# A change to a kernel

A Trainium2 kernel in Tile. Each change is traced through the code before it is run; then its result is given, and at the end why.

## The inputs

From the reference program:

~~~python
D_MODEL = 1024
BATCH = 1
SEQ = 256
DEPTH = 1
EPS = 1e-6
CONV_WIDTH = 4
MIX_WIDTH = 2 * D_MODEL
ATT_HEAD_DIM = 64
ATT_WIDTH = MIX_WIDTH // 4
ATT_HEADS = ATT_WIDTH // ATT_HEAD_DIM
Q_BLOCK = 128
SSD_HEAD_DIM = 64
SSD_WIDTH = MIX_WIDTH // 2
SSD_HEADS = SSD_WIDTH // SSD_HEAD_DIM
SSD_GROUPS = 2
SSD_STATE = 128
SSD_CHUNK = 128
SSD_CONV_DIM = SSD_WIDTH + 2 * SSD_GROUPS * SSD_STATE
DT_MIN = 0.001
DT_MAX = 0.1
LRU_WIDTH = MIX_WIDTH // 4
LRU_BLOCKS = 8
LRU_BLOCK_DIM = LRU_WIDTH // LRU_BLOCKS
LRU_C = 8.0
IN_SIZES = (ATT_WIDTH, ATT_WIDTH, ATT_WIDTH, ATT_WIDTH, ATT_HEADS,
            SSD_WIDTH, SSD_CONV_DIM, SSD_HEADS,
            LRU_WIDTH, LRU_WIDTH)
D_IN = sum(IN_SIZES)
DEPTH_2 = 2
MIX_WIDTH_2 = D_MODEL // 2
RET_HEAD_DIM = 128
RET_HEADS = MIX_WIDTH_2 // RET_HEAD_DIM
RET_CHUNK = 128
ROPE_BASE = 10000.0
RWKV_HEAD_DIM = 64
RWKV_HEADS = MIX_WIDTH_2 // RWKV_HEAD_DIM
DECAY_LORA = 64
AAA_LORA = 64
GATE_LORA = 128
CONV_WIDTH_2 = 3
N_GROUPS = 4
def setup_inputs(seed=0):
    out = dict(first_inputs(seed))
    for name, value in second_inputs(seed + 1).items():
        if name != "x":
            out[name + "_2"] = value
    return out
def setup_inputs(seed=0):
    import zlib
    import numpy as np
    out = dict(_drawn_inputs(seed))
    spreads = {}
    factors = {'q_norm_g': 7.177,
     'k_norm_g': 8.0,
     'ssd_conv_b': 2.712,
     'lru_b_a': 8.0,
     'lru_b_x': 8.0,
     'norm1_g_2': 4.027,
     'norm2_g_2': 4.43,
     'final_norm_g_2': 25.321,
     'b_ada_2': 3.425,
     'b_gate_2': 8.0,
     'ret_gn_g_2': 31.384,
     'rwkv_w_lora_2': 2.986,
     'rwkv_k_k_2': 200.0,
     'rwkv_k_a_2': 5.444,
     'rwkv_gn_g_2': 200.0,
     'b_router_group_2': 31.305,
     'b_router_expert_2': 21.041,
     'rwkv_w0_2': 3.062}
    for name, (base, spread) in spreads.items():
        noise = np.random.default_rng([zlib.crc32(name.encode()), seed]).standard_normal(out[name].shape)
        drawn = base * np.exp(spread * noise) if base else spread * noise
        out[name] = jnp.asarray(drawn.astype(out[name].dtype))
    for name, factor in factors.items():
        out[name] = (out[name] * factor).astype(out[name].dtype)
    return out
~~~

## The kernel

This version passes the check below. Parts that the changes do not touch are left out, as marked.

~~~python
import math
from contextlib import ExitStack
import numpy as np
import concourse.bass as bass
import concourse.tile as tile
from concourse import mybir
from concourse._compat import with_exitstack
F = mybir.dt.float32
I32 = mybir.dt.int32
AF = mybir.ActivationFunctionType
OP = mybir.AluOpType
AX = mybir.AxisListType
PSUM = bass.MemoryType.PSUM
D = 1024
NEG = -1.0e30
def _cols(v):
    v = np.asarray(v)
    return np.ascontiguousarray(v.reshape(-1, 128).T)
def _chunk(w):
    kp, n = w.shape
    return w.reshape(kp // 128, 128, n).transpose(1, 0, 2).reshape(128, -1)
def _rows(v):
    return np.broadcast_to(np.asarray(v).reshape(1, -1), (128, np.asarray(v).size))
class _Pack:
    def __init__(self):
        self.parts, self.at, self.n = [], {}, 0
    def add(self, name, a):
        a = np.asarray(a, np.float32) if not isinstance(a, np.ndarray) else a
        assert a.shape[0] == 128 and a.dtype == np.float32, (name, a.shape, a.dtype)
        self.at[name] = (self.n, a.shape[1])
        self.parts.append(a)
        self.n += a.shape[1]
    def done(self):
        return np.ascontiguousarray(np.concatenate(self.parts, axis=1))
def _at_rows(pairs, n=128):
    a = np.zeros((128, pairs[0][1].shape[-1] if pairs[0][1].ndim > 1 else 1), np.float32)
    for r, v in pairs:
        v = v.reshape(-1, a.shape[1])
        a[r:r + v.shape[0]] = v
    return a
def _constants():
# ... lines 42 to 55 left out
    c.add("inv", np.tile(inv, 2).reshape(128, 1))
# ... lines 57 to 83 left out
def _layout(inp):
# ... lines 85 to 91 left out
    k.add("qg", np.tile(g("q_norm_g")[0], 2).reshape(128, 1))
    k.add("kg", np.tile(g("k_norm_g")[0], 2).reshape(128, 1))
# ... lines 94 to 128 left out
    for l in range(2):
        G = lambda n: np.asarray(inp[n + "_2"])[l]
# ... lines 131 to 167 left out
FR = mybir.dt.float32r
COLS, FCOLS = 52784, 10240
AHEAD = 16
BANKS = {"mm": 4, "sm": 2, "acc": 2}
class Act:
    def __init__(self, f, hi=None, lo=None, own=()):
        self.f, self.hi, self.lo, self.own = f, hi, lo, own
class Dry:
    shape = ()
    def __getattr__(self, name):
        return self
    def __call__(self, *a, **k):
        return self
    def __getitem__(self, k):
        return self
    def __iter__(self):
        return iter(())
    def __enter__(self):
        return self
    def __exit__(self, *a):
        return False
class Plan:
    CHUNK = 4096
    def __init__(self, *rooms):
        self.rooms, self.items, self.chunks, self.windows = rooms, [], [], []
    def settle(self, end):
        self.end = end
        for it in self.items + self.chunks:
            it[2] = end if it[2] is None else it[2]
        first = {}
        for turn in range(400):
            k = self.place(first)
            if k is None:
                self.early()
                return
            first[k] = first.get(k, 0) + 1
        raise MemoryError("no plan")
    def place(self, first):
        every = self.items + self.chunks
        at, self.placed = [0] * len(every), [{}, {}]
# ... lines 208 to 230 left out
        self.at = at
# ... lines 232 to 237 left out
        for c, (n, use, drop, _) in enumerate(self.chunks):
# ... lines 239 to 257 left out
class Memory:
    def __init__(self, plan, tiles=None, fetch=None):
        self.plan, self.tiles, self.fetch = plan, tiles, fetch
        self.now, self.made, self.started, self.live, self.rings, self.got = 0, 0, 0, {}, {}, 0
        self.step()
    def step(self):
        self.now += 1
        while self.tiles is not None and self.started < len(self.plan.starts) and self.plan.starts[self.started] <= self.now:
            part, at = self.plan.at[len(self.plan.items) + self.started]
            self.fetch(self.started, self.tiles[part][:, at:at + Plan.CHUNK])
            self.started += 1
    def new(self, *sh, p=128, part=0):
        n = math.prod(sh)
        self.step()
        if self.tiles is None:
            self.plan.items.append([-(-n // 8) * 8, self.now, None, part])
            t = Dry()
        else:
            a = self.plan.at[self.made]
            t = self.tiles[part][0:p, a:a + n]
            if len(sh) > 1:
                names = "abcde"[:len(sh)]
                t = t.rearrange(f"p ({' '.join(names)}) -> p {' '.join(names)}", **{names[i]: sh[i] for i in range(1, len(sh))})
        self.live[id(t)] = (t, self.made)
        self.made += 1
        return t
    def free(self, *ts):
        self.step()
        for t in ts:
            _, k = self.live.pop(id(t))
            if self.tiles is None:
                self.plan.items[k][2] = self.now
    def chunk(self):
        self.step()
        if self.tiles is None:
            self.plan.chunks.append([Plan.CHUNK, self.now, None, 0])
        self.got += 1
        return self.got - 1
    def drop(self, k):
        self.step()
        if self.tiles is None:
            self.plan.chunks[k][2] = self.now
    def turn(self, key, *sh, bufs=2, p=128, part=0):
        if (key, sh) not in self.rings:
            self.rings[key, sh] = [[self.new(*sh, p=p, part=part) for _ in range(bufs)], -1]
        r = self.rings[key, sh]
        r[1] = (r[1] + 1) % bufs
        return r[0][r[1]]
    def done(self, *keys):
        for k in [k for k in self.rings if k[0] in keys]:
            self.free(*self.rings.pop(k)[0])
class Kernel:
    def __init__(self, ctx, tc, ap, out, cat, pat):
        self.ctx, self.tc, self.nc = ctx, tc, tc.nc
        self.ap, self.out, self.cat = ap, out, cat
        self.pat, self.lat = pat
        self.csts = {}
    def C(self, name, i=0, n=None):
        for pack, at in self.cat.items():
            if name in at and pack in self.csts:
                o, w = at[name]
                return self.csts[pack][:, o + i:o + i + (w if n is None else n)]
        raise KeyError(name)
    def P(self, name, i=0, n=1):
        o, w = self.pat[name]
        return self.pk[:, o + i:o + i + n]
    def L(self, l, name, i=0, n=1):
        o, w = self.lat[name]
        return self.lk[l][:, o + i:o + i + n]
    def load(self, src, engine=None):
        t = self.m.new(src.shape[-1])
        (engine or self.nc.gpsimd).dma_start(t, src)
        return t
# ... lines 331 to 349 left out
    def start(self, n, t):
        key = self.keys[n]
        src = self.ap[key[0]]
        for i in key[1:]:
            src = src[i]
        parts = 4 if key[0] == "wed" and key[2] == 31 else 1
        n_ = Plan.CHUNK // parts
        for i in range(parts):
            self.nc.sync.dma_start(t[:, i * n_:(i + 1) * n_], src[:, i * n_:(i + 1) * n_])
        self.chunks[n] = t
    def get(self, *key, k=8, hold=False):
        self.drop()
        while self.keys[self.m.got][0] == "ada" and key[0] != "ada":
            self.ada(*self.keys[self.m.got][1:])
            self.drop()
        n = self.m.chunk()
        assert self.keys[n] == key, (self.keys[n], key)
        v = (Dry() if self.m.tiles is None else self.chunks.pop(n)).rearrange("p (k n) -> p k n", k=k)
        if hold:
            self.held[id(v)] = (v, n)
        else:
            self.cur = n
        return v
    def drop(self, v=None):
        if v is not None:
            self.m.drop(self.held.pop(id(v))[1])
        elif self.cur is not None:
            self.m.drop(self.cur)
            self.cur = None
    def run(self, plan, dry):
        nc, tc, ctx, ap = self.nc, self.tc, self.ctx, self.ap
        pool = lambda name, **k: Dry() if dry else ctx.enter_context(tc.tile_pool(name=name, **k))
        self.small = pool("small", bufs=2)
        self.ps = pool("ps", bufs=1, space=PSUM)
        self.keys, self.chunks, self.cur, self.held, self.side = self.order(), {}, None, {}, []
        self.pool = pool
        self.m = m = Memory(plan, None if dry else [pool("memory", bufs=1).tile([128, COLS - FCOLS], F, name="memory"), None], self.start)
# ... lines 387 to 392 left out
        self.csts["cst"] = self.load(ap["cst"], nc.sync)
        self.ident = self.C("ident")
        self.pk = self.load(ap["pk"], nc.sync)
        self.csts["cst1"] = self.load(ap["cst1"], nc.sync)
        self.wfd = self.load(ap["wfd"], nc.sync)
        self.prep()
        plan.begin = m.now
        self.block1()
        for l in range(2):
            self.front(l)
            self.moe(l)
        V, o, rs, s = nc.vector, self.o, self.inv_rms(), slice(512, D)
        V.tensor_scalar(o[:, 0], o[:, 0], rs[:, 0:1], None, op0=OP.mult)
        nc.scalar.activation(o[:, 1, 0:512], o[:, 1, 0:512], AF.Copy, scale=rs[:, 1:2])
        V.scalar_tensor_tensor(o[:, 1, s], self.x[:, 1, s], rs[:, 1:2], self.fg[:, s], op0=OP.mult, op1=OP.mult)
        for t in range(2):
            nc.sync.dma_start(self.out.rearrange("b (t p) d -> p (b t) d", p=128)[:, t], o[:, t])
    def first(self):
        return self.tc.high_priority()
    def turn_part(self, spare):
        m = self.m
        m.step()
        if m.tiles is None:
            if spare:
                m.plan.windows.append([m.now + 1, None])
            elif m.plan.windows:
                m.plan.windows[-1][1] = m.now
            return
        if m.tiles[1] is not None:
            self.part.close()
        self.part = ExitStack()
        name = "spare" if spare else "parts"
        m.tiles[1] = self.part.enter_context(self.tc.tile_pool(name=name, bufs=1)).tile([128, FCOLS], F if spare else FR, name=name)
    @property
    def mm(self):
        return self.nc.tensor.matmul
    def psb(self, tag="sm", name="pst"):
        return self.ps.tile([128, 512], F, tag=tag, bufs=BANKS[tag], name=name)
    def split(self, f, n=4):
        hi, lo = self.m.new(n, 256, part=1), self.m.new(n, 256, part=1)
        for s in (slice(i, i + 4) for i in range(0, n, 4)):
            self.nc.scalar.activation(hi[:, s], f[:, s], AF.Copy)
            self.nc.vector.tensor_tensor(lo[:, s], f[:, s], hi[:, s].bitcast(F), op=OP.subtract)
        return Act(f, hi, lo, (hi, lo))
    def unit(self, src, a, n=1024):
        hi, lo = [self.m.turn(m, 1024, bufs=2, part=1)[:, 0:n].rearrange("p (a b) -> p a b", a=a) for m in ("whi", "wlo")]
        with self.first():
            self.nc.scalar.activation(hi, src, AF.Copy)
            self.nc.vector.tensor_tensor(lo, src, hi.bitcast(F), op=OP.subtract)
        self.flush()
        return hi, lo
    def mm3(self, jobs, left):
        for out, w, a, start, _ in jobs:
            for n in range(2):
                self.mm(out, *((w[0], a[n]) if left else (a[n], w[0])), start and n == 0, False)
        for out, w, a, _, stop in jobs:
            self.mm(out, *((w[1], a[0]) if left else (a[0], w[1])), False, stop)
    def fm_pair(self, w, act, m, K=8):
        p = self.psb("mm").rearrange("p (m t) -> p m t", m=2)
        u = None
        for i in range(2):
            if K == 8:
                u, o = self.unit(w[:, :, (m + i) * 128:(m + i + 1) * 128], 8), 0
            else:
                u, o = u or self.unit(w[:, :, m * 128:(m + 2) * 128], 4), i * 128
            self.mm3([(p[:, i, :], [v[:, k, o:o + 128] for v in u], (act.hi[:, k, :], act.lo[:, k, :]), k == 0, k == K - 1) for k in range(K)], True)
        return p
    def tm(self, w, act):
        pp = [self.psb("mm") for _ in range(2)]
        ts = [slice(t * 128, (t + 1) * 128) for t in range(2)]
        for q in range(4):
            u = self.unit(w[:, 2 * q:2 * q + 2, :], 2)
            self.mm3([(pp[t], [v[:, k % 2, :] for v in u], (act.hi[:, k, ts[t]], act.lo[:, k, ts[t]]), k == 0, k == 7)
                      for t in range(2) for k in (2 * q, 2 * q + 1)], False)
        return pp
    def tm_out(self, w, act, accs, first, last):
        ts = [slice(t * 128, (t + 1) * 128) for t in range(2)]
        for k in range(4):
            u = self.unit(w[:, k:k + 1, :], 1)
            end = last and k == 3
            jobs = [(accs[t][h], [v[:, 0, h * 512:(h + 1) * 512] for v in u], (act.hi[:, k, ts[t]], act.lo[:, k, ts[t]]),
                     first and k == 0, end) for t in range(2) for h in range(2)]
            for some in (jobs[0:2], jobs[2:4]) if end else (jobs,):
                self.mm3(some, False)
    def rsqrt(self, out, in_, scale, eps, tmp):
        self.nc.vector.tensor_scalar(tmp, in_, scale, eps, op0=OP.mult, op1=OP.add)
        self.newton(out, tmp)
    def newton(self, out, v):
        V = self.nc.vector
        y = self.small.tile(list(out.shape), F, name="rsy")
        w = self.small.tile(list(out.shape), F, name="rsw")
        V.tensor_scalar(w.bitcast(I32), v.bitcast(I32), 1, None, op0=OP.logical_shift_right)
        V.tensor_scalar(y.bitcast(I32), w.bitcast(I32), -1, 0x5F3759DF, op0=OP.mult, op1=OP.add)
        V.tensor_scalar(v, v, -0.5, None, op0=OP.mult)
        for n in range(3):
            V.tensor_tensor(w, y, y, op=OP.mult)
            V.tensor_tensor(w, w, v, op=OP.mult)
            V.scalar_tensor_tensor(out if n == 2 else y, w, 1.5, y, op0=OP.add, op1=OP.mult)
    def squares(self, t, h):
        if (t, h) == (0, 0):
            self.ss = self.small.tile([128, 2, 2], F, name="ss")
        sq = self.m.turn("sq", 512)
        self.nc.scalar.activation(sq, self.x[:, t, h * 512:(h + 1) * 512], AF.Square, scale=D ** -0.5, accum_out=self.ss[:, t, h:h + 1])
    def add_x(self, accs, last=False):
        for t in range(2):
            for h in range(2):
                s = slice(h * 512, (h + 1) * 512)
                v = self.x[:, t, s]
                self.nc.vector.tensor_tensor(v, v, accs[t][h], op=OP.add)
                self.squares(t, h)
                if last and (t, h) != (1, 1):
                    self.nc.gpsimd.tensor_tensor(self.o[:, t, s], v, self.fg[:, s], op=OP.mult)
    def last_gain(self):
        self.fg = self.m.new(D)
        for h in range(2):
            p = self.psb("mm")
            for j in range(4):
                self.mm(p[:, j * 128:(j + 1) * 128], self.L(1, "fg", 4 * h + j).to_broadcast([128, 128]), self.ident, True, True)
            self.nc.scalar.activation(self.fg[:, h * 512:(h + 1) * 512], p, AF.Copy)
    def inv_rms(self):
        rs, v = [self.small.tile([128, 2], F, name=n) for n in ("rs", "ms")]
        self.nc.vector.scalar_tensor_tensor(v, self.ss[:, :, 0], 1e-6, self.ss[:, :, 1], op0=OP.add, op1=OP.add)
        self.newton(rs, v)
        self.m.done("sq")
        return rs
    def scale_x(self, xn, rs):
        self.nc.vector.tensor_scalar(xn[:, 0], self.x[:, 0], rs[:, 0:1], None, op0=OP.mult)
        self.nc.scalar.activation(xn[:, 1], self.x[:, 1], AF.Copy, scale=rs[:, 1:2])
    def flip(self, v, by8, use):
        for k in range(0, 8, 2):
            p = self.psb("mm").rearrange("p (k t) -> p k t", k=2)
            for t in range(2):
                for i in range(2):
                    self.nc.tensor.transpose(p[:, i, t * 128:(t + 1) * 128], v[:, t, k + i::8] if by8 else v[:, t, (k + i) * 128:(k + i + 1) * 128], self.ident)
            use(k, p)
    def norm_T(self, gain, shift=None):
        nc, m = self.nc, self.m
        V, A = nc.vector, nc.scalar
        xn = m.new(2, D)
        self.scale_x(xn, self.inv_rms())
        hi, lo = m.new(8, 256, part=1), m.new(8, 256, part=1)
        def on_act(out, in_, k):
            if shift is None:
                A.activation(out, in_, AF.Copy, scale=gain(k))
            else:
                A.activation(out, in_, AF.Identity, scale=gain(k), bias=shift(k))
        def on_dve(out, in_, k):
            V.tensor_scalar(out, in_, gain(k), 0.0 if shift is None else shift(k), op0=OP.mult, op1=OP.add)
        def use(k, p):
            f = m.turn("nf", 2, 256)
            for i in range(2):
                on_act(hi[:, k + i, :], p[:, i, :], k + i)
                on_dve(f[:, i], p[:, i, :], k + i)
            V.tensor_tensor(lo[:, k:k + 2], f, hi[:, k:k + 2].bitcast(F), op=OP.subtract)
        self.flip(xn, False, use)
        m.done("nf")
        m.free(xn)
        return Act(None, hi, lo, (hi, lo))
    @staticmethod
    def weave(chain, dense):
        for n in chain:
            for _ in range(1 if n is None else n):
                next(dense, None)
    def block1(self):
        nc, tc, ap, C, P = self.nc, self.tc, self.ap, self.C, self.P
        V, A, T = nc.vector, nc.scalar, nc.tensor
        mem = self.m
# ... lines 560 to 587 left out
        fac = self.small.tile([48, 1], F, name="fac")
        A.activation(fac, P("alog")[0:48], AF.Exp)
        V.tensor_scalar(val, sp, fac, -1.0, op0=OP.mult, op1=OP.mult)
        CS, RS = big(256), big(256)
# ... lines 592 to 595 left out
        ini = self.small.tile([48, 1], F, name="ini")
# ... lines 597 to 612 left out
        def conv(p, raw, out, j, wn, bn, nt):
            V.memset(raw[:, 0:3], 0.0)
            A.activation(raw[:, 3:259], p, AF.Copy)
            A.activation(out, p, AF.Identity, scale=P(wn, 3 * nt + j), bias=P(bn, j))
            for i in range(3):
                V.scalar_tensor_tensor(out, raw[:, i:i + 256], P(wn, i * nt + j), out, op0=OP.mult, op1=OP.add)
# ... lines 619 to 638 left out
        def silu(out, p):
            sg = e2("sg")
            A.activation(sg, p, AF.Sigmoid)
            V.tensor_tensor(out, sg, p, op=OP.mult)
        def turned(which, gcol, sc, qn):
            for t in range(2):
                p = self.psb().rearrange("p (j t) -> p j t", j=4)
                for j in range(4):
                    T.transpose(p[:, j, :], qn[t][:, j * 128:(j + 1) * 128], self.ident)
                V.tensor_scalar(qkv[which][:, :, t * 128:(t + 1) * 128], p, P(gcol), sc, op0=OP.mult, op1=OP.mult)
        def proj():
            last = None
            for which, gcol, sc in ((4, "qg", 0.125), (5, "kg", 1.0)):
# ... lines 652 to 654 left out
                for t in range(2):
                    qs, sq = e2("qs", bufs=4), e2("sq")
                    qn.append(qs)
                    st8 = self.small.tile([128, 8], F, name="st8")
                    tm8 = self.small.tile([128, 8], F, name="tm8")
# ... lines 660 to 680 left out
        def gates():
# ... lines 682 to 690 left out
            for g in range(2):
                w = self.get("w1", 8 + g)
                pp = self.tm(w, act)
                for t in range(2):
# ... lines 695 to 697 left out
                    s1_ = self.small.tile([128, 1], F, name="gss")
                    t1_ = self.small.tile([128, 1], F, name="gst")
# ... lines 700 to 724 left out
        def lru():
            nl = [self.small.tile([128, 4], F, name=f"nl{i}", bufs=1) for i in range(6)]
# ... lines 727 to 761 left out
        def ssd():
# ... lines 763 to 767 left out
            CB = big(4, 128)
# ... lines 769 to 800 left out
            for g in range(2):
                pys = [self.psb("acc", name="pys") for _ in range(2)]
                for e4 in range(2):
                    h0 = 8 * g + 4 * e4
                    R = e2("Rm", 4, 256)
# ... lines 806 to 825 left out
        def attention():
# ... lines 827 to 831 left out
            for t in range(2):
                n, S = t + 1, 128 * (t + 1)
                for jj in range(2):
                    lg, PT = e2("lg", 4, 256)[:, :, 0:S], e2("PT", 4, 2, 128)
                    mx = self.small.tile([128, 4], F, name="mx")
                    sm = self.small.tile([128, 4], F, name="sm")
# ... lines 838 to 851 left out
                    for h0 in range(0, 4, 4 // n):
                        p = self.psb()
                        pv = p.rearrange("p (h s q) -> p h s q", h=4 // n, s=n)
                        for i in range(4 // n):
                            for s in range(n):
                                T.transpose(pv[:, i, s, :], lg[:, h0 + i, s * 128:(s + 1) * 128], self.ident)
                        if h0:
                            V.tensor_copy(PT[:, h0:h0 + 4 // n, 0:n, :], pv)
# ... lines 860 to 873 left out
        for _ in d:
# ... lines 875 to 878 left out
        for _ in d:
# ... lines 880 to 882 left out
        accs = [[self.psb("mm", name="po") for _ in range(2)] for _ in range(2)]
        for n, f in enumerate((hl, z[0], z[1])):
            m = self.split(f)
            self.tm_out(self.get("wo1", n, k=4), m, accs, n == 0, False)
            mem.free(f, *m.own)
        V.tensor_tensor(ya, ya, z[2], op=OP.mult)
        ma = big()
        for h in range(2):
            p = self.psb().rearrange("p (j t) -> p j t", j=2)
            for i in range(2):
                for t in range(2):
                    T.transpose(p[:, i, t * 128:(t + 1) * 128], ya[:, t, (2 * h + i) * 128:(2 * h + i + 1) * 128], self.ident)
            A.activation(ma[:, 2 * h:2 * h + 2, :], p, AF.Copy)
        m = self.split(ma)
        self.tm_out(self.get("wo1", 3, k=4), m, accs, False, True)
        mem.free(ya, z[2], ma, *m.own)
        mem.done("whi", "wlo")
        mem.free(tok, self.pk, self.csts.pop("cst1"))
        self.add_x(accs)
    def prep(self):
        nc = self.nc
        self.lk, self.mod, self.rows = [], [], []
        for l in range(2):
            self.lk.append(self.load(self.ap["lk"][l], nc.sync))
            self.mod.append(self.m.new(48))
        self.sc = self.small.tile([128, 8], F, name="csil", bufs=1)
        nc.scalar.activation(self.sc, self.P("c", 0, 8), AF.Sigmoid)
        nc.vector.tensor_tensor(self.sc, self.sc, self.P("c", 0, 8), op=OP.mult)
        self.spread_c()
    def spread_c(self):
        self.cs40 = self.m.new(8, 40)
        self.nc.gpsimd.memset(self.cs40, 0.0)
        self.nc.gpsimd.tensor_copy(self.cs40[:, :, 8:9], self.sc[:, :, None])
    def rotary(self):
        nc = self.nc
        pos_f = self.m.new(256)
        pos = pos_f.bitcast(I32)
        nc.gpsimd.dma_start(pos, self.ap["pos"].to_broadcast([128, 256]))
        self.cosT = self.m.new(256)
        self.sinT = self.m.new(256)
        ang, n = self.m.new(256), self.m.new(256)
        G, A = nc.gpsimd, nc.scalar
        G.tensor_copy(ang, pos)
        G.tensor_scalar(ang, ang, self.C("inv"), None, op0=OP.mult)
        G.tensor_scalar(n, ang, 1.0 / (2.0 * math.pi), None, op0=OP.mult)
        G.tensor_scalar(n, n, 12582912.0, None, op0=OP.add)
        G.tensor_scalar(n, n, -12582912.0, None, op0=OP.add)
# ... lines 930 to 941 left out
        nc, V = self.nc, self.nc.vector
# ... lines 943 to 956 left out
    def columns(self):
# ... lines 958 to 961 left out
        for l in range(2):
            at = [n for n, r in enumerate(self.rows) if r[0] == l]
            if at:
                s = slice(4 * self.rows[at[0]][1], 4 * self.rows[at[-1]][1] + 4)
                o = self.mod[l][:, s].rearrange("p (i j) -> p i j", j=4)
                b = self.L(l, "bada", s.start, s.stop - s.start).rearrange("p (i j) -> p i j", j=4)
# ... lines 968 to 970 left out
    def flush(self, n=None):
        while self.side and n != 0:
            self.side.pop(0)()
            n = None if n is None else n - 1
    def gain_of(self, l, which):
        self.flush()
        s = self.small.tile([128, 8], F, name="gain")
        o = 24 * which
        self.nc.vector.scalar_tensor_tensor(s, self.mod[l][:, o + 8:o + 16], 1.0, self.L(l, "n1" if not which else "n2", 0, 8),
                                            op0=OP.add, op1=OP.mult)
        return (lambda k: s[:, k:k + 1]), (lambda k: self.mod[l][:, o + k:o + k + 1])
    def gate_b(self, l, which):
        self.flush()
        g = self.m.new(D)
        o = 16 if which == 0 else 40
        for h in range(2):
            p = self.psb()
            for j in range(4):
                k = o + 4 * h + j
                self.mm(p[:, j * 128:(j + 1) * 128], self.mod[l][:, k:k + 1].to_broadcast([128, 128]), self.ident, True, True)
            self.nc.scalar.activation(g[:, h * 512:(h + 1) * 512], p, AF.Copy)
        return g
    def front(self, l):
        nc, tc, ap, C, mem = self.nc, self.tc, self.ap, self.C, self.m
        V, A, T = nc.vector, nc.scalar, nc.tensor
        L = lambda n, i=0, k=1: self.L(l, n, i, k)
        big = lambda *sh: mem.new(*(sh or (4, 256)))
        e2 = lambda name, *sh, bufs=2: mem.turn(name, *(sh or (2, 256)), bufs=bufs)
        for n in ("cstf", "cstr"):
            self.csts[n] = self.load(ap[n])
        lora = self.load(ap["lora"][l])
        if l:
            self.spread_c()
        gain, shift = self.gain_of(l, 0)
        act = self.norm_T(gain, shift)
        ws = {}
        def w2(tile_):
            c = tile_ // 4
            if c not in ws:
                ws.clear()
                ws[c] = self.get("w2", l, c)
            return ws[c], tile_ % 4
        def mix(t0, out):
            w, m = w2(t0)
            p = self.fm_pair(w, act, m)
            raw, d = e2("raw", 2, 257), e2("shd")
            V.memset(raw[:, :, 0:1], 0.0)
            A.activation(raw[:, :, 1:257], p, AF.Copy)
            V.tensor_tensor(d, raw[:, :, 0:256], raw[:, :, 1:257], op=OP.subtract)
            mi = t0 if t0 < 2 else t0 - 2
            for i in range(2):
                V.scalar_tensor_tensor(out[:, i, :], d[:, i, :], L("mu", mi + i), raw[:, i, 1:257], op0=OP.mult, op1=OP.add)
# ... lines 1023 to 1028 left out
        kx, rx, vx = big(), big(), big()
        for n, t in enumerate((kx, rx, vx)):
            for i in (0, 2):
                mix(4 + 4 * n + i, t[:, i:i + 2])
# ... lines 1033 to 1035 left out
        def gate(wg, b, hf_, i, out):
            p = self.fm_pair(wg, act, i)
            for q in range(2):
                A.activation(out[:, q], p[:, q, :], AF.Sigmoid, bias=L("bg", 8 * b + 4 * hf_ + i + q))
# ... lines 1040 to 1101 left out
        for _ in d:
# ... lines 1103 to 1105 left out
        y, mg, g1, gb = ys["rwkv"], ys["merged"], ys["gate"], ys["res"]
# ... lines 1107 to 1119 left out
        accs = [[self.psb("mm", name="po") for _ in range(2)] for _ in range(2)]
# ... lines 1121 to 1130 left out
    def retention(self, l, w2, act, ys):
        nc, C, mem = self.nc, self.C, self.m
        V, A, T = nc.vector, nc.scalar, nc.tensor
# ... lines 1134 to 1152 left out
        w, _ = w2(36)
# ... lines 1154 to 1157 left out
        w, _ = w2(40)
# ... lines 1159 to 1164 left out
        po = [self.psb("acc", name="rpo") for _ in range(2)]
        for h in range(4):
            p = self.psb("mm")
# ... lines 1168 to 1180 left out
    def retained(self, l, ys, po, gr):
        nc, C, mem = self.nc, self.C, self.m
        V, A, T = nc.vector, nc.scalar, nc.tensor
# ... lines 1184 to 1187 left out
        for t in range(2):
            m4 = self.small.tile([128, 4], F, name="m4")
            v4_ = self.small.tile([128, 4], F, name="v4")
            t4 = self.small.tile([128, 4], F, name="t4")
# ... lines 1192 to 1205 left out
            p = self.psb("mm").rearrange("p (j t) -> p j t", j=2)
# ... lines 1207 to 1213 left out
    def rwkv(self, l, ys, lx, kx, rx, vx, lora):
        nc, C, mem = self.nc, self.C, self.m
        V, A, T = nc.vector, nc.scalar, nc.tensor
        L = lambda n, i=0, k=1: self.L(l, n, i, k)
# ... lines 1218 to 1245 left out
        KAP = math.exp(-0.5)
        Lc = big()
        one = C("one").to_broadcast([128, 128])
# ... lines 1249 to 1254 left out
        A.activation(kh, kh, AF.Exp, scale=-0.5)
        mid = self.small.tile([128, 4, 2, 1], F, name="mid")
        fin = self.small.tile([128, 4], F, name="fin")
# ... lines 1258 to 1260 left out
        V.tensor_tensor(L8, L8, mid8.to_broadcast([128, 8, 128]), op=OP.subtract)
        V.tensor_tensor(fin[:, :, None], Lc[:, :, 127:128], mid[:, :, 1, :], op=OP.add)
        A.activation(fin, fin, AF.Exp, scale=-KAP)
        V.tensor_tensor(sw, Lc, sw, op=OP.subtract)
        A.activation(sw, sw, AF.Exp, scale=-KAP)
        yield
        v4 = lambda t: t.rearrange("p j (c t) -> p j c t", c=2)
        V.tensor_tensor(kh, kh, kk, op=OP.mult)
        mem.free(kk)
        PR = big(4, 2, 2, 128)
        V.tensor_tensor(PR[:, :, :, 0, :], v4(sw), v4(kh), op=OP.mult)
        mem.free(sw)
        EB = big()
        A.activation(EB, Lc, AF.Exp, scale=KAP)
        A.activation(Lc, Lc, AF.Exp, scale=-KAP)
        V.tensor_tensor(kh, kh, aa, op=OP.mult)
        KB = big(4, 2, 2, 128)
# ... lines 1278 to 1281 left out
        nka = self.small.tile([128, 4], F, name="nka")
# ... lines 1283 to 1285 left out
        V.tensor_tensor(aa, aa, kx, op=OP.mult)
# ... lines 1287 to 1310 left out
        N = big(16, 128)
# ... lines 1312 to 1324 left out
        X = Xs[0]
        mem.free(N)
        S = big(4, 64)
        hs = lambda h: slice(h * 64, (h + 1) * 64)
        def scores(out, c, a, b, mask):
            for u in range(2):
                r = slice(64 * u, 64 * u + 64)
                p = self.psb().rearrange("p (j t) -> p j t", j=4)
                for j in range(4):
                    self.mm(p[:, j, :], KB[r, j, c, a, :], PR[r, j, c, b, :], True, True)
                V.tensor_tensor(out[:, u::2, :], p, C(mask)[:, None, :].to_broadcast([128, 4, 128]), op=OP.mult)
# ... lines 1336 to 1404 left out
        A.activation(rv, rv, AF.Exp, scale=-0.5)
        V.tensor_tensor(y, y, rv, op=OP.mult)
        for j in range(4):
            V.scalar_tensor_tensor(y[:, j], y[:, j], L("gn_g", j), bv[:, j], op0=OP.mult, op1=OP.add)
        V.tensor_tensor(y, y, gg, op=OP.mult)
        mem.free(sq, rv, gg, bv)
        yield
    def inverse(self, N, Xs):
        nc, mem, C = self.nc, self.m, self.C
        V, A, T = nc.vector, nc.scalar, nc.tensor
        big = lambda *sh: mem.new(*sh)
        DN = big(16, 32)
# ... lines 1417 to 1441 left out
        XD, XT = big(16, 32), big(16, 32)
        for dst, src in ((XD, Xb.rearrange("p i t -> p t i")), (XT, Xb)):
            W = mem.turn("W", 16, 2, 16)
# ... lines 1445 to 1452 left out
        X = big(16, 128)
        Xs.append(X)
        nc.gpsimd.memset(X, 0.0)
        bank = lambda: self.psb().rearrange("p (h j) -> p h j", h=16)
# ... lines 1457 to 1465 left out
        for i in range(16):
            for b in range(4):
                r = slice(32 * b, 32 * b + 32)
                self.mm(p[r, i, :], B1[r, i, :], XD[r, i, :], True, True)
                self.mm(q[r, i, :], XD[r, i, :], B1[r, i, :], True, True)
        for b in range(4):
            r = slice(32 * b, 32 * b + 32)
            V.tensor_tensor(X[r, :, 32 * b:32 * b + 32], XD[r], p[r], op=OP.subtract)
        V.tensor_tensor(XT, XT, q, op=OP.subtract)
        mem.free(B1, XD, DN)
        XT2 = mem.new(16, 64, p=64)
        nc.gpsimd.memset(XT2[0:32, :, 32:64], 0.0)
        for b in range(2):
            V.tensor_copy(XT2[32 * b:32 * b + 32, :, 32 * b:32 * b + 32], XT[32 * b:32 * b + 32])
# ... lines 1480 to 1482 left out
        for i in range(16):
            for b in (0, 64):
                lo, hi = slice(b, b + 32), slice(b + 32, b + 64)
                self.mm(p[hi, i, :], N[lo, i, b + 32:b + 64], XT[lo, i, :], True, True)
        for b in (0, 64):
# ... lines 1488 to 1490 left out
        for i in range(16):
            for b in (0, 64):
                lo, hi = slice(b, b + 32), slice(b + 32, b + 64)
                self.mm(p[lo, i, :], B2[hi, i, :], X[hi, i, b + 32:b + 64], True, True)
            self.mm(q[32:64, i, :], X[32:64, i, 32:64], B2[32:64, i, :], True, True)
# ... lines 1496 to 1509 left out
            for i in range(8):
                self.mm(p[0:64, i, :], B3[64:128, 8 * g + i, :], X[64:128, 8 * g + i, 64:128], True, True)
            A.activation(X[0:64, 8 * g:8 * g + 8, 64:128], p[0:64], AF.Copy, scale=-1.0)
        mem.free(B3, XT2)
        yield
    def moe(self, l):
        nc, tc, ap, C, mem = self.nc, self.tc, self.ap, self.C, self.m
        V, A, T = nc.vector, nc.scalar, nc.tensor
        own = {}
        def sm(name, *sh):
            own[name] = mem.new(*sh)
            return own[name]
        def done(*keep):
            mem.free(*[own.pop(n) for n in list(own) if n not in keep])
        wrl = self.load(ap["wr"][l])
        wr = wrl.rearrange("p (j n) -> p j n", j=8)
        gain, shift = self.gain_of(l, 1)
        gb = self.gate_b(l, 1)
        zero = self.small.tile([128, 1], mybir.dt.bfloat16, name="zero")
        nc.gpsimd.memset(zero, 0.0)
        acc = [[self.psb(("acc", "sm")[h], name="acc") for h in range(2)] for _ in range(2)]
        for t in range(2):
            for h in range(2):
                self.mm(acc[t][h], zero.to_broadcast([128, 128]), zero.to_broadcast([128, 512]), True, False)
        p = self.psb("mm")
        for j in range(8):
            self.mm(p[:, 0:36], shift(j).to_broadcast([128, 128]), wr[:, j, :], j == 0, j == 7)
        br, wg_ = sm("br", 36), sm("wg_", 8, 36)
        V.tensor_tensor(br, p[:, 0:36], self.L(l, "br", 0, 36), op=OP.add)
        for j in range(8):
            V.tensor_scalar(wg_[:, j], wr[:, j], gain(j), None, op0=OP.mult)
        xT = mem.new(8, 256, part=1)
        self.flip(self.x, True, lambda k, p: [V.tensor_copy(xT[:, k], p[:, 0]), A.activation(xT[:, k + 1], p[:, 1], AF.Copy)])
        rs = self.inv_rms()
        p = self.psb("mm")
        for t in range(2):
            for j in range(8):
                self.mm(p[:, t * 36:t * 36 + 36], xT[:, j, t * 128:(t + 1) * 128], wg_[:, j, :], j == 0, j == 7)
# ... lines 1548 to 1553 left out
        def first_max(name, v, m, n):
            mx, eq, oh = sm(name + "m", m, 1), sm(name + "e", m, n), sm(name + "o", m, n)
            io = C("io9", 0, n)[:, None, :].to_broadcast([128, m, n])
            V.tensor_reduce(mx, v, axis=AX.X, op=OP.max)
            V.tensor_tensor(eq, v, mx.to_broadcast([128, m, n]), op=OP.is_equal)
            V.tensor_tensor(eq, eq, io, op=OP.mult)
            mi = sm(name + "i", m, 1)
            V.tensor_reduce(mi, eq, axis=AX.X, op=OP.min)
            V.tensor_tensor(oh, io, mi.to_broadcast([128, m, n]), op=OP.is_equal)
            return mx, oh
        m1, o1 = first_max("a", el, 8, 8)
        gm, og = first_max("g", gl, 2, 4)
        V.scalar_tensor_tensor(el, o1, NEG, el, op0=OP.mult, op1=OP.add)
        m2, o2 = first_max("b", el, 8, 8)
        both = sm("both", 8, 8)
        V.tensor_tensor(both, o1, o2, op=OP.add)
        og8 = og.rearrange("p t g -> p (t g)")[:, :, None].to_broadcast([128, 8, 8])
        asg, wgt = sm("asg", 2, 32), sm("wgt", 2, 32)
        by8 = lambda a: a.rearrange("p t (g e) -> p (t g) e", e=8)
        V.tensor_tensor(by8(asg), both, og8, op=OP.mult)
        one = C("one").to_broadcast([128, 128])
        p = self.psb("mm")
        self.mm(p[:, 0:64], C("strict"), asg.rearrange("p t e -> p (t e)"), True, False)
        self.mm(p[:, 32:64], one, asg[:, 0], False, True)
        count = self.psb("mm")[:, 0:32]
        self.mm(count, one, asg[:, 0], True, False)
        self.mm(count, one, asg[:, 1], False, True)
        pos = sm("pos", 2, 32)
        V.scalar_tensor_tensor(pos, p[:, 0:64].rearrange("p (t e) -> p t e", t=2), 1.0, asg, op0=OP.add, op1=OP.mult)
        ge, pg = sm("gx", 2, 4), sm("pg", 2, 1)
        V.tensor_tensor(ge, gl, gm.to_broadcast([128, 2, 4]), op=OP.subtract)
        A.activation(ge, ge, AF.Exp)
        V.tensor_reduce(pg, ge, axis=AX.X, op=OP.add)
        V.reciprocal(pg, pg)
        e2_, w1_, w2_ = [sm(n, 8, 1) for n in ("e2_", "w1_", "w2_")]
        V.tensor_tensor(e2_, m2, m1, op=OP.subtract)
        A.activation(e2_, e2_, AF.Exp)
        V.tensor_scalar(w1_, e2_, 1.0, None, op0=OP.add)
        V.reciprocal(w1_, w1_)
        V.tensor_tensor(w1_.rearrange("p (t g) o -> p t (g o)", t=2), w1_.rearrange("p (t g) o -> p t (g o)", t=2), pg.to_broadcast([128, 2, 4]), op=OP.mult)
        V.tensor_tensor(w2_, w1_, e2_, op=OP.mult)
        V.tensor_tensor(o1, o1, w1_.to_broadcast([128, 8, 8]), op=OP.mult)
        V.tensor_tensor(o2, o2, w2_.to_broadcast([128, 8, 8]), op=OP.mult)
        V.tensor_tensor(o1, o1, o2, op=OP.add)
        V.tensor_tensor(by8(wgt), o1, og8, op=OP.mult)
        done("wgt", "pos")
        mem.free(wrl)
        io = C("io32", 1, 32)[:, None, :].to_broadcast([128, 4, 32])
        S = mem.new(2, 4, 32)
        def places(g, t):
            V.tensor_tensor(S[:, t], io, pos[:, t, 4 * g:4 * g + 4, None].to_broadcast([128, 4, 32]), op=OP.is_equal)
        def group(g):
            for t in range(2):
                places(g, t)
                V.tensor_scalar(S[:, t], S[:, t], rs[:, t:t + 1], None, op0=OP.mult)
            XG = mem.turn("XG", 8, 128, bufs=1, part=1)
            for j in range(0, 8, 4):
                p = self.psb("mm").rearrange("p (j s) -> p j s", j=4)
# ... lines 1612 to 1620 left out
        def back(g):
            for t in range(2):
                places(g, t)
                V.tensor_tensor(S[:, t], S[:, t], wgt[:, t, 4 * g:4 * g + 4, None].to_broadcast([128, 4, 32]), op=OP.mult)
            SWT = mem.turn("SWT", 256, bufs=1)
            p = self.psb("mm")
            for t in range(2):
                T.transpose(p[:, t * 128:(t + 1) * 128], S[:, t].rearrange("p e s -> p (e s)"), self.ident)
            A.activation(SWT, p[:, 0:256], AF.Copy)
            return SWT
        nxt = group(0)
        over, cum, nov = sm("over", 32), sm("cum", 32), sm("nov", 1)
        V.tensor_scalar(over, count, 32.5, None, op0=OP.is_gt)
        V.tensor_tensor_scan(cum, C("one").to_broadcast([128, 32]), over, 0.0, op0=OP.mult, op1=OP.add)
        V.tensor_tensor(cum, cum, over, op=OP.mult)
        V.tensor_reduce(nov, over, axis=AX.X, op=OP.add)
        novi = sm("novi", 1).bitcast(I32)
        V.tensor_copy(novi, nov)
        wov = sm("wov", 2, 32)
        V.tensor_scalar(wov, pos, 32.5, None, op0=OP.is_gt)
        V.tensor_tensor(wov, wov, wgt, op=OP.mult)
        self.overflow(l, rs, acc, gain, shift, cum, novi, wov, gb)
        done("wgt", "pos")
        SWT = back(0)
        for e in range(32):
            g, q = divmod(e, 4)
            if q == 0:
                XG = nxt
                Y = mem.turn("Y", D, bufs=1, part=1)
            s, ps = slice(32 * q, 32 * q + 32), []
            for n in ("weg", "weu"):
                w = self.get(n, l, e)
                ps.append(self.psb("mm")[:, 0:128])
                for j in range(8):
                    for c in range(4):
                        self.mm(ps[-1][32 * c:32 * c + 32, :], XG[:, j, s], w[:, j, 128 * c:128 * c + 128], j == 0, j == 7)
            hid, h4 = mem.turn("hid", 4, 32, bufs=1), mem.turn("h4", 4, 32, bufs=1)
            hf = hid.rearrange("p j f -> p f j")
            pg, pu = [p.rearrange("p (f j) -> p f j", j=4) for p in ps]
            A.activation(hf, pg, AF.Sigmoid)
            V.tensor_tensor(hf, hf, pg, op=OP.mult)
            V.tensor_tensor(hf, hf, pu, op=OP.mult)
            V.transpose(h4.rearrange("p j s -> p (j s)"), hid.rearrange("p j f -> p (j f)"))
            if q == 3 and g < 7:
                nxt = group(g + 1)
            if (l, e) == (1, 30):
                self.last_gain()
            wd = self.get("wed", l, e, k=4)
            p = self.psb("mm")
            for j in range(4):
                for c in range(4):
                    self.mm(p[32 * c:32 * c + 32, 0:256], h4[:, j, :], wd[:, j, 256 * c:256 * c + 256], j == 0, j == 3)
            r = slice(32 * q, 32 * q + 32)
            for c in range(4):
                s = slice(256 * c, 256 * c + 256)
                V.tensor_tensor(Y[r, s], p[32 * c:32 * c + 32, 0:256], gb[32 * c:32 * c + 32, s], op=OP.mult)
            if q == 3:
                for t in range(2):
                    for h in range(2):
                        self.mm(acc[t][h], SWT[:, t * 128:(t + 1) * 128], Y[:, h * 512:(h + 1) * 512], False, e == 31)
                if g < 7:
                    SWT = back(g + 1)
        done()
        mem.free(gb, S)
        mem.done("SWT", "XG", "Y", "hid", "h4")
        if l == 0:
            self.turn_part(False)
        else:
            self.o = mem.new(2, D)
        self.add_x(acc, l == 1)
    def load_value(self, t, **k):
        return 0 if self.m.tiles is None else self.nc.values_load(t, **k)
    def overflow(self, l, rs, acc, gain, shift, cum, novi, wov, gb):
        nc, tc, ap, C, mem = self.nc, self.tc, self.ap, self.C, self.m
        V, A, T = nc.vector, nc.scalar, nc.tensor
        n = self.load_value(novi[0:1, 0:1], min_val=0, max_val=16)
        it = mem.new(1)
        V.memset(it, 0.0)
        sel, wc, ei, ef = [mem.new(k) for k in (32, 2, 1, 1)]
        eii = ei.bitcast(I32)
        tmp = mem.new(2, 32)
        with tc.If(n > 0):
            with tc.For_i(0, n, 1):
                V.tensor_scalar(it, it, 1.0, None, op0=OP.add)
                V.tensor_scalar(sel, cum, it, None, op0=OP.is_equal)
                V.tensor_tensor(tmp, wov, sel[:, None, :].to_broadcast([128, 2, 32]), op=OP.mult)
                V.tensor_reduce(wc, tmp, axis=AX.X, op=OP.add)
                V.tensor_tensor(tmp[:, 0], C("io32", 0, 32), sel, op=OP.mult)
                V.tensor_reduce(ef, tmp[:, 0], axis=AX.X, op=OP.add)
                V.tensor_copy(eii, ef)
                e = self.load_value(eii[0:1, 0:1], engines=[mybir.EngineType.SP], min_val=0, max_val=31)
                for t in range(2):
                    diag, wt = mem.new(128), mem.new(512, part=1)
                    V.tensor_scalar(diag, self.ident, rs[:, t:t + 1], None, op0=OP.mult)
                    pp = [self.psb("mm", name="ovp") for _ in range(2)]
                    for k in range(0, 8, 4):
                        p = self.psb("mm").rearrange("p (k t) -> p k t", k=4)
# ... lines 1718 to 1721 left out
                        for j in range(k, k + 4):
                            for g, nm in enumerate(("weg", "weu")):
                                nc.sync.dma_start(wt, ap[nm][l, bass.ds(e, 1), :, j * 512:(j + 1) * 512].rearrange("o p f -> p (o f)"))
                                self.mm(pp[g], hT[:, j - k], wt, j == 0, j == 7)
# ... lines 1726 to 1731 left out
                    p = self.psb("mm")
                    for j in range(4):
                        T.transpose(p[:, j * 128:(j + 1) * 128], hh[:, j::4], self.ident)
                    A.activation(hq.rearrange("p j t -> p (j t)"), p, AF.Copy)
                    mem.free(hh)
                    wt = mem.new(512, part=1)
                    pp = [self.psb("mm", name="ovp") for _ in range(2)]
# ... lines 1739 to 1744 left out
                    for h in range(2):
                        V.scalar_tensor_tensor(xt, pp[h], wc[:, t:t + 1], gb[:, h * 512:(h + 1) * 512], op0=OP.mult, op1=OP.mult)
                        self.mm(acc[t][h], self.ident, xt, False, False)
                    mem.free(xt)
        mem.free(it, sel, wc, ei, ef, tmp)
@with_exitstack
def tile_kernel(ctx: ExitStack, tc: tile.TileContext, ap, out, cat, pat):
    plan = Plan(COLS - FCOLS, FCOLS)
    k = Kernel(ctx, Dry(), ap, out, cat, pat)
    k.run(plan, True)
    plan.settle(k.m.now + 1)
    k = Kernel(ctx, tc, ap, out, cat, pat)
    k.run(plan, False)
    k.part.close()
def kernel(**inputs):
# ... lines 1760 to 1764 left out
    for name, a in arrays.items():
        feed[f"in_{name}_dram"] = a
        ap[name] = nc.dram_tensor(f"in_{name}_dram", a.shape, mybir.dt.from_np(a.dtype), kind="ExternalInput").ap()
    out = nc.dram_tensor("out_0_dram", (1, 256, D), F, kind="ExternalOutput").ap()
# ... lines 1769 to 1773 left out
~~~

## The check

Each version is built for the chip and then run in the instruction-level simulator with its race detector on. The run must end, and the outputs must be finite and agree with the reference within bounds. A version can fail by a data race, a semaphore race, a deadlock, NaN or inf, wrong values, a read of memory that it has not written, or a refusal by the build. The simulator fills memory that was never written with NaN and refuses most reads of bytes that still belong to an earlier tile. Tile gives a tile its slot at its first write; tiles of one tag take their slots in the order in which the code first writes them, while other ready work may be reordered; a deadlock over slots is found when the kernel is built.

## Change 1, to the kernel above

~~~diff
--- before.py
+++ after.py
@@ -426,6 +426,14 @@
     @property
     def mm(self):
         return self.nc.tensor.matmul
+    def fill(self, n):
+        now, zero, p = self.tc.cur_priority, self.zero, self.psb("mm")
+        if self.m.tiles is None:
+            return
+        self.tc.cur_priority = now + 2000
+        for _ in range(n):
+            self.mm(p, zero.to_broadcast([128, 128]), zero.to_broadcast([128, 512]), True, True)
+        self.tc.cur_priority = now
     def psb(self, tag="sm", name="pst"):
         return self.ps.tile([128, 512], F, tag=tag, bufs=BANKS[tag], name=name)
     def split(self, f, n=4):
@@ -908,6 +916,8 @@
         self.sc = self.small.tile([128, 8], F, name="csil", bufs=1)
         nc.scalar.activation(self.sc, self.P("c", 0, 8), AF.Sigmoid)
         nc.vector.tensor_tensor(self.sc, self.sc, self.P("c", 0, 8), op=OP.mult)
+        self.zero = self.small.tile([128, 1], mybir.dt.bfloat16, name="zero", bufs=1)
+        nc.gpsimd.memset(self.zero, 0.0)
         self.spread_c()
     def spread_c(self):
         self.cs40 = self.m.new(8, 40)
@@ -1001,6 +1011,7 @@
         lora = self.load(ap["lora"][l])
         if l:
             self.spread_c()
+        self.fill(32)
         gain, shift = self.gain_of(l, 0)
         act = self.norm_T(gain, shift)
         ws = {}
@@ -1525,8 +1536,7 @@
         wr = wrl.rearrange("p (j n) -> p j n", j=8)
         gain, shift = self.gain_of(l, 1)
         gb = self.gate_b(l, 1)
-        zero = self.small.tile([128, 1], mybir.dt.bfloat16, name="zero")
-        nc.gpsimd.memset(zero, 0.0)
+        zero = self.zero
         acc = [[self.psb(("acc", "sm")[h], name="acc") for h in range(2)] for _ in range(2)]
         for t in range(2):
             for h in range(2):
@@ -1647,6 +1657,8 @@
             if q == 0:
                 XG = nxt
                 Y = mem.turn("Y", D, bufs=1, part=1)
+                if g == 7:
+                    nc.gpsimd.memset(Y[96:128], 0.0)
             s, ps = slice(32 * q, 32 * q + 32), []
             for n in ("weg", "weu"):
                 w = self.get(n, l, e)
@@ -1671,17 +1683,40 @@
                 for c in range(4):
                     self.mm(p[32 * c:32 * c + 32, 0:256], h4[:, j, :], wd[:, j, 256 * c:256 * c + 256], j == 0, j == 3)
             r = slice(32 * q, 32 * q + 32)
+            if e == 31:
+                V.tensor_tensor(Y1, p[:, 0:256], gb1, op=OP.mult)
+                first = {}
+                for n, (t, c) in enumerate(((0, 0), (0, 2), (1, 1), (1, 3), (0, 1), (0, 3), (1, 0), (1, 2))):
+                    a, o = slice(32 * c, 32 * c + 32), acc[t][c // 2][:, c % 2 * 256:c % 2 * 256 + 256]
+                    i = self.mm(o, SWT1[a, t * 128:(t + 1) * 128], Y1[a], False, n > 3)
+                    if mem.tiles is not None:
+                        if n > 3:
+                            tc.add_manual_dep(i.ins, first[t, c // 2].name, mybir.DependencyInfo(mybir.DependencyClass.Sync, mybir.DependencyReason.DATA))
+                        first[t, c // 2] = i.ins
+                break
             for c in range(4):
                 s = slice(256 * c, 256 * c + 256)
                 V.tensor_tensor(Y[r, s], p[32 * c:32 * c + 32, 0:256], gb[32 * c:32 * c + 32, s], op=OP.mult)
-            if q == 3:
+            if q == 3 or e == 30:
                 for t in range(2):
                     for h in range(2):
-                        self.mm(acc[t][h], SWT[:, t * 128:(t + 1) * 128], Y[:, h * 512:(h + 1) * 512], False, e == 31)
-                if g < 7:
+                        self.mm(acc[t][h], SWT[:, t * 128:(t + 1) * 128], Y[:, h * 512:(h + 1) * 512], False, False)
+                if q == 3:
                     SWT = back(g + 1)
+                if e == 27:
+                    SWT1, Y1, gb1 = [mem.new(256) for _ in range(3)]
+                    for c in range(4):
+                        a = slice(32 * c, 32 * c + 32)
+                        nc.gpsimd.tensor_copy(gb1[a], gb[a, 256 * c:256 * c + 256])
+                    for t in range(2):
+                        V.tensor_tensor(S[:, t], io, pos[:, t, 31:32, None].to_broadcast([128, 4, 32]), op=OP.is_equal)
+                        V.tensor_tensor(S[:, t], S[:, t], wgt[:, t, 31:32, None].to_broadcast([128, 4, 32]), op=OP.mult)
+                    p = self.psb("mm")
+                    for t in range(2):
+                        T.transpose(p[:, t * 128:(t + 1) * 128], S[:, t].rearrange("p e s -> p (e s)"), self.ident)
+                    A.activation(SWT1, p[:, 0:256], AF.Copy)
         done()
-        mem.free(gb, S)
+        mem.free(gb, S, SWT1, Y1, gb1)
         mem.done("SWT", "XG", "Y", "hid", "h4")
         if l == 0:
             self.turn_part(False)
~~~

### Trace

1. The diff, hunk by hunk.
 - New `fill(n)`: takes one tag `"mm"` bank, lowers priority by 2000, and issues `n` zero matmuls with start and stop set.
 - `prep`: `self.zero`, a bf16 `[128, 1]` in pool `small` with `bufs=1`, memset on GpSimd.
 - `front`: `self.fill(32)` before `gain_of` and `norm_T`.
 - `moe`: the local zero tile becomes `self.zero`.
 - `moe`, g == 7: `Y[96:128]` is cleared.
 - e == 31: `Y1`, `gb1`, `SWT1`, eight K=32 matmuls into the four `acc` banks, manual dependencies, `break`.
 - The `Y` matmuls for the last group move to e == 30 with stop False.
 - e == 27: allocates and builds `SWT1`, `gb1`; frees come after the loop.

2. `self.zero`. `nc.gpsimd.memset(self.zero, 0.0)` is in `prep`, which `run` calls before `block1`, `front` and `moe`. Both readers therefore come after the writer under that name. Its tag has one slot and one tile for the whole kernel, so no later tile asks for the slot. The old version had two slots of the same size, so `small` does not grow. In the dry run `self.small` is a `Dry`, and `self.zero` exists before `fill` reads it.

3. `fill` and slots. Could the delayed first write of `p` block the mm ring for ever? Tiles of a tag are first written in code order, so the mm tiles of `flip` wait for `fill`'s first matmul. That matmul needs only `self.zero` and a free mm slot. At layer 0 the earlier mm tiles include the four `po` accumulators, released by `add_x`, which precedes `front`. At layer 1 the earlier mm tiles are expert products, read before `add_x(acc, ...)`. None of those readers depends on `fill`. A lower priority costs time and forms no cycle. The four `po` banks taken later in `front` need `fill`'s bank back, and its 32 matmuls have no unmet input.

4. `fill` and values. All 32 write `[128, 512]` fp32, one full 2 KiB bank, with K=128, so row tiles do not differ. `first_mm` clears bits of that bank alone. Nobody reads it, and the next mm tile there opens its own group. `cur_priority` is restored on the real path and never changed on the dry one.

5. Group 7 with `Y`. At e=28, q=0, `Y` is the single ring buffer last read by the group 6 matmuls at e=27. The memset of rows 96 to 127 is a tracked write after read. At e=28, 29 and 30, Vector writes rows 0:32, 32:64 and 64:96, all 1024 columns. At e=30 the condition `q == 3 or e == 30` issues four matmuls over all 128 rows. `SWT` rows 96:128 carry expert 31's weights, but multiply zeros. No row is NaN: 96 rows written by Vector plus 32 by GpSimd. For e=3, `q == 3` gives matmuls and `back(1)`; for e=27, `back(7)`; for e=31 the `break` comes first, so `back(8)` is never reached.

6. `SWT1`. `S[:, t]` is `[128, 4, 32]`; `pos[:, t, 31:32, None]` is `[128, 1, 1]`, broadcast over four copies. After the transpose, partition 32c+s holds the weight of slot s of expert 31 for each c, with t*128 as column offset. `S` was last read by the transposes of `back(7)`, a tracked reuse. `io` covers 1 to 32, so places beyond 32 match nothing, as in `places`. `pos` and `wgt` live until `done()` after the loop.

7. `Y1` and indices. The down projection puts output columns 256c to 256c+255 on partitions 32c to 32c+31 of `p`. `gb1[a]` copies `gb[a, 256 * c:256 * c + 256]`, so one full-width product equals the old four. For c=0 the target is `acc[t][0][:, 0:256]`; c=1, `acc[t][0][:, 256:512]`; c=3, `acc[t][1][:, 256:512]`. The eight pairs cover t in {0,1} and c in {0..3} once each. The Vector product reads one PSUM operand, starts at partition 0 everywhere, and writes SBUF. GpSimd touches only SBUF here.

8. Row tiles into one bank. The Trainium skill's PSUM page says two TensorE writes from different row tiles of one tiling mode into one bank and quadrant collide, and queue order does not prevent it. Order: (0,0) row tile 0 into `acc[0][0]`; (0,2) row tile 2 into `acc[0][1]`; (1,1) row tile 1 into `acc[1][0]`; (1,3) row tile 3 into `acc[1][1]`. Four banks, no clash. Then (0,1) uses row tile 1 on `acc[0][0]`: does it overlap (0,0)? Its key `first[0, 0]` is (0,0), and the edge has class `Sync`. (0,3) keys `first[0, 1]`, which is (0,2); (1,0) keys `first[1, 0]`, which is (1,1); (1,2) keys `first[1, 1]`, which is (1,3). Each bank has exactly two such matmuls, so each clashing pair has one edge. The edge points from the dependent to the earlier instruction, which is the direction `issue_after` uses too.

9. The `add_manual_dep` call omits `reason`. The printed lines do not show whether it is required, so a small build risk stays open.

10. Neighbours before the eight. The e=30 matmuls use K=128 and occupy all row groups of the array, and the expert 31 column-tiled matmuls with K=128 lie between them and the K=32 ones. The expert 31 operands also wait for Vector's `Y1`, which waits for those later PE products. Matmuls complete in program order on the tensor engine, so the earlier acc writes are finished by then.

11. Flags. The opening zero matmul sets the bits of all 512 columns of each acc bank. Every later one passes start False, so each adds. The stop flags on n > 3 cover half a bank, and `last_mm` changes nothing on hardware. The count code already ends `p[:, 0:64]` with a stop on `p[:, 32:64]` and then reads all of it, so a partial stop region is accepted. `add_x` reads acc after both writers.

12. Planned memory. `SWT1`, `Y1`, `gb1` add 768 columns of part 0 from e=27 to the end, made in the same order in both runs and freed once per layer. `place` is partly left out, so its fit cannot be totalled; 768 of 42544 columns is small. Each is fully written first: `gb1` by four copies, `SWT1` over `[128, 256]`, `Y1` by one product.

13. Weighing. The riskiest access is (0,1) after (0,0) in `acc[0][0]` from another row tile; the line `tc.add_manual_dep(i.ins, first[t, c // 2].name, ...)` with class `Sync` closes it. Residual doubt lies with the builder's handling of that call and with the planner. The forecast is that the version passes.

Verdict before the run: it passes the check (chance of passing: 84 in 100).

### Result

The version failed with a data race.

~~~text
PsumBankConflict: PSUM bank conflict (core 0): PE WRITE(acc_5529) and the earlier PE WRITE(acc_5529) both use PSUM bank 6, partitions 0-31, and nothing orders them: the earlier instruction is PE instruction #6679 and engine PE is only synchronized with PE instructions through #6672. PSUM collision: two Tensor Engine matmuls from different row tiles (stationary operands at SBUF partitions 0 and 32, tiling mode 32x128) write the same PSUM bank quadrant (partitions 0-127 and 0-127) without ordering. The PE array runs different row tiles of one tiling mode concurrently; on trn2 this is NRT error 1004 (PSUM_COLLISION) at 4 or more fp32 columns per matmul and silently wrong sums at 1-2 columns.
Prior Instruction I-9232 :  PE Matmult wait:S[DVE_49]>=1246 out=[dt.float32@acc_5529_set:[[512, 128], [1, 256]]] in=[dt.float32@memory_64_set+5528:[[42544, 32], [1, 256]], dt.float32@memory_64_set+5272:[[42544, 32], [1, 128]]] start_tensor_calc=False stop_tensor_calc=False tile_size=(32, 128) tile_position=(0, 0) 
Current Instruction I-9236 :  PE Matmult out=[dt.float32@acc_5529_set+256:[[512, 128], [1, 256]]] in=[dt.float32@memory_64_set+1366936:[[42544, 32], [1, 256]], dt.float32@memory_64_set+1366680:[[42544, 32], [1, 128]]] start_tensor_calc=False stop_tensor_calc=True tile_size=(32, 128) tile_position=(32, 0)  update:S[PE_49]+=8
~~~

## Trying a fix

The prior write, I-9232, is pair (0,0): 32 rows at tile position (0, 0), columns 0:256 of `acc[0][0]`. The current write, I-9236, is the fifth of the eight, pair (0,1): tile position (32, 0), columns 256:512 of the same bank. Step 8 named this pair and trusted the `Sync` edge of `add_manual_dep`, yet I-9236 prints no wait, and PE is synchronized with itself only through #6672, before #6679. Queue order does not separate row tiles, and disjoint columns do not help. The other three banks repeat the slip. A repair must give each bank one row tile. Rows for c=2h and c=2h+1 form one 64-row tile; zeros off the two blocks of `Y1` let one K=64 matmul fill bank `acc[t][h]`, needing no edge.

~~~diff
--- before.py
+++ after.py
@@ -1685,13 +1685,9 @@
             r = slice(32 * q, 32 * q + 32)
             if e == 31:
-                V.tensor_tensor(Y1, p[:, 0:256], gb1, op=OP.mult)
-                first = {}
-                for n, (t, c) in enumerate(((0, 0), (0, 2), (1, 1), (1, 3), (0, 1), (0, 3), (1, 0), (1, 2))):
-                    a, o = slice(32 * c, 32 * c + 32), acc[t][c // 2][:, c % 2 * 256:c % 2 * 256 + 256]
-                    i = self.mm(o, SWT1[a, t * 128:(t + 1) * 128], Y1[a], False, n > 3)
-                    if mem.tiles is not None:
-                        if n > 3:
-                            tc.add_manual_dep(i.ins, first[t, c // 2].name, mybir.DependencyInfo(mybir.DependencyClass.Sync, mybir.DependencyReason.DATA))
-                        first[t, c // 2] = i.ins
+                V.tensor_tensor(Y1, p[:, 0:256][:, None, :].to_broadcast([128, 2, 256]), gb1, op=OP.mult)
+                for t in range(2):
+                    for h in range(2):
+                        a = slice(64 * h, 64 * h + 64)
+                        self.mm(acc[t][h], SWT1[a, t * 128:(t + 1) * 128], Y1[a].rearrange("p h f -> p (h f)"), False, True)
                 break
             for c in range(4):
@@ -1705,8 +1701,9 @@
                     SWT = back(g + 1)
                 if e == 27:
-                    SWT1, Y1, gb1 = [mem.new(256) for _ in range(3)]
+                    SWT1, Y1, gb1 = mem.new(256), mem.new(2, 256), mem.new(2, 256)
+                    V.memset(gb1, 0.0)
                     for c in range(4):
                         a = slice(32 * c, 32 * c + 32)
-                        nc.gpsimd.tensor_copy(gb1[a], gb[a, 256 * c:256 * c + 256])
+                        nc.gpsimd.tensor_copy(gb1[a, c % 2], gb[a, 256 * c:256 * c + 256])
                     for t in range(2):
                         V.tensor_tensor(S[:, t], io, pos[:, t, 31:32, None].to_broadcast([128, 4, 32]), op=OP.is_equal)
~~~

Four matmuls now write four different banks, one row tile each, so no pair of row tiles shares a bank. `gb1` is cleared on Vector before the GpSimd copies, and the zero blocks add nothing to the sums. The three tiles take 1280 columns instead of 768, and the left-out planner may refuse that, though 512 more of 42544 is little. The K=128 writes of e=30 precede the `Y1` wait. A fault after this point, in layer 1, could still show. Chance of passing: 84 in 100.

The patched version passed the check.

The run confirms that one row tile per `acc` bank removes the conflict in both layers, and that 1280 planned columns fit. The patch cures the fault rather than adding order; it was not run on a chip. It gives up the eight K=32 matmuls and their manual dependencies for four K=64 ones, with a 512-column `Y1` that is half zeros. The try says that a repair must give each bank one row tile, which is too strict: a semaphore wait of the later matmul on the earlier one would also keep the two writes apart.

## Why change 1 failed

The deciding rule is in the message and in the Trainium skill's PSUM page: two TensorE writes from different row tiles of one tiling mode into one bank and quadrant need synchronization, and program order alone does not give it. Tile adds only queue order between these two TensorE instructions, and the manual edge became no semaphore; why the builder emitted none is not shown.

Before the change every product of `SWT` and `Y` went into `acc` with K=128, so no two row tiles met in a bank.

At 256 columns an overlap gives error 1004. The hazard is real on the chip; whether the interleaved order spaces this pair far enough there was not run.

The trace in hindsight. Step 8 went wrong. It found the exact pair and the exact rule, then closed it with "the edge has class `Sync`", assuming that this class yields a semaphore wait between two instructions of one engine. Nothing printed showed that it does, and Tile leaves two TensorE accesses to one bank in queue order. An unproven edge was the sole guard, which was visible before the run. Step 13 repeated the closure.

Step 10 covers the K=128 writes before the tail and not the pairs inside it. Step 9's doubt about the omitted `reason` is settled: the build accepted the call. The index arithmetic of steps 6 and 7 holds; the patched version keeps `SWT1` and the same placement of blocks, and its values agree with the reference. Step 12's doubt about the planner is also settled, since the patched version asks for more columns and fits.

To carry over. When a change makes matmuls from different row tiles of one tiling mode write one PSUM bank in the same quadrant, look for a real semaphore wait or an explicit drain between them; queue order or a manual dependency between two TensorE instructions does not by itself show one, and disjoint columns do not remove the collision.
